# A change to a kernel

A Trainium2 kernel in raw Bass. Each change is traced through the code before it is run; then its result is given, and at the end why.

## The inputs

From the reference program:

~~~python
D_MODEL = 1024
BATCH = 1
SEQ = 128
DEPTH = 2
DEC_BATCH = 1
DEC_SEQ = 1024
PAST_LEN = 128
GRID_W = 64
EPS = 1e-6
N_BRANCH = 3
FN_WIDTH = D_MODEL // 4
FN_GROUPS = 4
POOL_WINDOWS = (2, 4, 8, 16)
POOL_WIDTH = D_MODEL // 4
POOL_GC = POOL_WIDTH // len(POOL_WINDOWS)
N_HEADS = 8
QK_NOPE = D_MODEL // 16
QK_ROPE = D_MODEL // 32
V_DIM = D_MODEL // 16
Q_RANK = D_MODEL // 4
KV_RANK = D_MODEL // 8
ATT_WIDTH = N_HEADS * V_DIM
ROPE_THETA = 10000.0
Q_BLOCK = 128
IN_SIZES = (FN_WIDTH, FN_WIDTH, POOL_WIDTH, POOL_WIDTH, Q_RANK, KV_RANK, QK_ROPE, ATT_WIDTH, N_BRANCH * D_MODEL)
IN_WIDTH = sum(IN_SIZES)
kernel_name = "hybrid_fourier_pool_mla_diffusion_step"
_drawn_inputs = setup_inputs
def setup_inputs(seed: int = 0) -> dict:
    key = jax.random.key(seed)
    ks = jax.random.split(key, 24)
    f32 = jnp.float32
    def nrm(k, shape, s):
        return jax.random.normal(k, shape, f32) * s
    return {
        'x_prompt': nrm(ks[0], (BATCH, SEQ, D_MODEL), 1.0),
        'x_sample': nrm(ks[1], (DEC_BATCH, DEC_SEQ, D_MODEL), 1.0),
        'cache_ckv': nrm(ks[2], (DEC_BATCH, DEPTH, PAST_LEN, KV_RANK), 1.0),
        'cache_krope': nrm(ks[3], (DEC_BATCH, DEPTH, PAST_LEN, QK_ROPE), 1.0),
        'c': nrm(ks[4], (DEC_BATCH, D_MODEL), 1.0),
        'c_ctx': nrm(ks[5], (D_MODEL,), 1.0),
        'norm_g': 1.0 + nrm(ks[6], (DEPTH, D_MODEL), 0.02),
        'w_mod': nrm(ks[7], (DEPTH, D_MODEL, 3 * D_MODEL), 0.5 * D_MODEL ** -0.5),
        'b_mod': nrm(ks[8], (DEPTH, 3 * D_MODEL), 0.01),
        'w_in': nrm(ks[9], (DEPTH, D_MODEL, IN_WIDTH), D_MODEL ** -0.5),
        'pool_w': nrm(ks[10], (DEPTH, len(POOL_WINDOWS), POOL_GC, POOL_GC), POOL_GC ** -0.5),
        'pool_scale': 1.0 + nrm(ks[11], (DEPTH, POOL_WIDTH), 0.02),
        'q_norm_g': 1.0 + nrm(ks[12], (DEPTH, Q_RANK), 0.02),
        'w_q_up': nrm(ks[13], (DEPTH, Q_RANK, N_HEADS * (QK_NOPE + QK_ROPE)), Q_RANK ** -0.5),
        'kv_norm_g': 1.0 + nrm(ks[14], (DEPTH, KV_RANK), 0.02),
        'w_kv_up': nrm(ks[15], (DEPTH, KV_RANK, N_HEADS * (QK_NOPE + V_DIM)), KV_RANK ** -0.5),
        'w_br_a': nrm(ks[16], (DEPTH, FN_WIDTH, D_MODEL), FN_WIDTH ** -0.5),
        'w_br_b': nrm(ks[17], (DEPTH, POOL_WIDTH, D_MODEL), POOL_WIDTH ** -0.5),
        'w_br_c': nrm(ks[18], (DEPTH, ATT_WIDTH, D_MODEL), ATT_WIDTH ** -0.5),
        'w_out': nrm(ks[19], (DEPTH, D_MODEL, D_MODEL), D_MODEL ** -0.5),
        'final_norm_g': 1.0 + nrm(ks[20], (D_MODEL,), 0.02),
    }
def setup_inputs(seed=0):
    import zlib
    import numpy as np
    out = dict(_drawn_inputs(seed))
    spreads = {}
    factors = {'cache_ckv': 8.0,
     'cache_krope': 8.0,
     'norm_g': 2.944,
     'b_mod': 3.979,
     'pool_scale': 8.0,
     'q_norm_g': 8.0,
     'w_q_up': 2.746,
     'kv_norm_g': 2.918,
     'final_norm_g': 2.947}
    for name, (base, spread) in spreads.items():
        noise = np.random.default_rng([zlib.crc32(name.encode()), seed]).standard_normal(out[name].shape)
        drawn = base * np.exp(spread * noise) if base else spread * noise
        out[name] = __import__('jax').numpy.asarray(drawn.astype(out[name].dtype))
    for name, factor in factors.items():
        out[name] = (out[name] * factor).astype(out[name].dtype)
    return out
~~~

## The kernel

This version passes the check below. Parts that the changes do not touch are left out, as marked.

~~~python
import numpy as np
from concourse import mybir
from concourse.alu_op_type import AluOpType as ALU
F32 = mybir.dt.float32
F32R = mybir.dt.float32r
ACT = mybir.ActivationFunctionType
AX = mybir.AxisListType
P = 128
D = 1024
DEPTH = 2
SEQ = 128
LAT = 1024
PAST = 128
TOK = LAT + SEQ
TT = TOK // P
KF = D // P
CH = 384
NCH = TOK // CH
CT = CH // P
HEADS = 8
NOPE, ROPE, VDIM = 64, 32, 64
QR, KVR = 256, 128
KEYS = LAT + PAST + SEQ
KS = KEYS // P
# ... lines 25 to 27 left out
COL_AIN, COL_AZ, COL_BIN, COL_BZ, COL_Q, COL_KV, COL_CZ, COL_G = 0, 256, 512, 768, 1024, 1280, 1440, 1952
LATENT = QR + KVR + 32
TOK_UNITS = tuple((COL_AIN + P * i, P) for i in range(2)) + tuple((COL_Q + P * i, min(P, LATENT - P * i)) for i in range(4))
# ... lines 31 to 34 left out
KVW = 224
def make_tables():
# ... lines 37 to 77 left out
    for g, w in enumerate(WINDOWS):
        rows = slice(64 * (g % 2), 64 * (g % 2) + 64)
        for e, (start, length) in enumerate(((0, LAT), (LAT - PAD, LAT), (0, SEQ), (SEQ - PAD, SEQ))):
# ... lines 81 to 83 left out
            edge[rows, g // 2, e] = w / (hi - lo + 1.0)
    return {"seq_dft": seq_dft, "chan_dft": chan, "rope_rows": rope_rows, "q_scale": q_scale,
            "edge": edge, "ident": np.eye(P), "vec_zero": np.zeros((P, 2, P))}
def bank_plan():
    phases = []
# ... lines 89 to 96 stand in the diff
        add(l, "feat", 0, 6, 3 * len(FEAT_COLS))
        add(l, "turn", 0, 6, 14)
        add(l, "pool", 6, 2, 6)
        add(l, "val", 6, 2, KS)
        add(l, "seq", 6, 2, 12)
# ... lines 102 to 113 left out
        if l + 1 < DEPTH:
            add(l + 1, "norm", 6, 2, NCH * KF)
# ... lines 116 to 118 left out
        plan[key] = (first, banks, [used[first + i] for i in range(banks)])
        for i in range(banks):
            used[first + i] += len(range(i, count, banks))
    return plan
GATE_ROWS = 17
# ... lines 124 to 130 stand in the diff
def later_item(n):
    n0 = later(GATE_ROWS)[0]
    return ("later", n) if n < n0 else ("last", n - n0)
TILES = HEADS * TT
GROUPS = 5
K_CHUNKS = ((0, 512), (512, 1024), (1024, 1280))
# ... lines 137 to 190 left out
def hybrid_step(nc, x_prompt, x_sample, cache_ckv, cache_krope, c, c_ctx, norm_g, w_mod, b_mod, w_in,
# ... lines 192 to 198 left out
        def put(self, name, shape, dt=F32):
            t = nc.alloc_sbuf_tensor_at(name, [P] + shape, dt, offset=self.at)
            self.at += (4 * int(np.prod(shape)) + 31) // 32 * 32
            assert self.at <= self.end, name
            return t
# ... lines 204 to 212 left out
    ident = const.put("ident", [P])
# ... lines 214 to 236 left out
    modT = const.put("modT", [2, 24, 2])
    scaleT = const.put("scaleT", [KF, 2])
    vecT = const.put("vecT", [84])
    silu_c = const.put("silu_c", [KF, 2])
# ... lines 241 to 257 left out
    bs = region("br").put("split_br", [4, 2, KF, P], F32R)
    wlat = Region(starts["br"][0] + 4 * 2 * 2 * KF * P, SZ_BR + SZ_WS).put("split_latent", [2, KF, LATENT], F32R)
    raw = region("raw").put("raw", [4, KF, P])
    r = region("xy")
    XH = r.put("xn_high", [KF, TOK], F32R)
    XL = r.put("xn_low", [KF, TOK], F32R)
# ... lines 264 to 277 left out
    atok = r.put("fourier_in", [TT, 256])
    qlat = r.put("qlat", [TT, QR])
    kvk = r.put("kvk", [KS, KVW])
# ... lines 281 to 298 left out
    xhat = r.put("xhat", [CT, D])
# ... lines 300 to 304 left out
    prod = r.put("products", [2, CH])
    wbr_at = r.at
    wbr = r.put("branch_weights", [2, 4, P])
    wbr_high = r.put("branch_weights_high", [2, 4, P], F32R)
# ... lines 309 to 315 stand in the diff
        if name not in sems:
            sems[name] = nc.alloc_semaphore(name)
        return sems[name]
    bank_full = [S(f"bank_full{b}") for b in range(8)]
    bank_free = [S(f"bank_free{b}") for b in range(8)]
# ... lines 321 to 323 left out
    def item(l, phase, n):
        first, banks, start = plan[(l, phase)]
        return first + n % banks, start[n % banks] + n // banks
    def pe_takes(pe, l, phase, n):
        b, use = item(l, phase, n)
        if use:
            pe.wait_ge(bank_free[b], use)
        return b
    def filled(eng, l, phase, n):
        b, use = item(l, phase, n)
        eng.wait_ge(bank_full[b], use + 1)
        return b
    def read_out(eng, l, phase, n):
        b, use = item(l, phase, n)
        eng.wait_ge(bank_free[b], use + 1)
    units = []
    unit_at = {}
    def unit(key, srcs, split, release):
        unit_at[key] = len(units)
        units.append((srcs, split, release))
# ... lines 344 to 347 left out
    def split_unit(key, srcs, dest, release):
        nonlocal n_split
        unit(key, srcs, n_split, None)
        split_plan.append((unit_at[key], dest, last_in.get(dest)))
        last_in[dest] = release
# ... lines 353 to 364 stand in the diff
        for u in range(3 * KF):
            for uu in {0: (0, 1), 1: ()}.get(u, (u,)):
                split_unit(("gate", l, uu), [(0, KF, wcols(w_in, l, COL_G + (uu // KF) * D + (uu % KF) * P))],
                           uu % 2, (l, "gate", 3 * uu + 2))
                if uu < 2:
                    in_place[unit_at[("gate", l, uu)]] = uu
            for n in (later(u) if l == 0 else ()):
                lm, m = LATER[n]
                unit(("later", n), [(0, KF, wcols(w_mod, lm, m * P))], None, (16 * (n + 1),))
        for u in range(8):
            split_unit(("out", l, u), [(0, KF, wcols(w_out, l, u * P))], (0, 1, 2, 3, 4, 5, 0, 1)[u],
# ... lines 376 to 392 left out
    split_k = {key: split_no[n] for key, n in unit_at.items() if n in split_no}
# ... lines 394 to 405 left out
    def load_units(sp, lo, hi):
        for n in range(lo, hi):
            srcs = units[n][0]
            if n >= 4:
                _, k, release = units[n - 4]
                if k is not None:
                    sp.wait_ge(S("split_low"), k + 1)
                elif len(release) == 1:
                    sp.wait_ge(S("mod_sum"), release[0])
                else:
                    filled(sp, *release)
            for k0, k1, src in srcs:
                sp.dma_start(raw_unit(n)[:, k0:k1, :], src).then_inc(raw_in[n % 4], 16)
# ... lines 419 to 425 left out
    def rows_arrived(eng, ch, times):
        eng.wait_ge(S(f"rows_in{ch}"), 16 * CT * times)
    def low_done(eng, n):
        eng.wait_ge(S("xn_low_even"), (n + 1) // 2)
        if n // 2:
            eng.wait_ge(S("xn_low_odd"), n // 2)
    Y_PIECES = [(ch, j) for ch in range(NCH) for j in range(KF - 1)] + [(ch, KF - 1) for ch in range(NCH)]
    def y_low_done(eng, l, ch):
        eng.wait_ge(S("y_low"), NCH * KF * l + (18, 22, 24)[ch])
# ... lines 435 to 439 left out
    def _(sp):
        sp.dma_start(ident[:], tab["ident"]).then_inc(S("ident_in"), 16)
        for row, src in ((0, b_mod[0].rearrange("(r p) -> r p", p=P)), (24, b_mod[1].rearrange("(r p) -> r p", p=P)),
                         (48, norm_g.rearrange("l (r p) -> (l r) p", p=P)),
                         (64, pool_scale.rearrange("l (r p) -> (l r) p", p=P)),
                         (68, c.rearrange("a (r p) -> (a r) p", p=P)),
                         (76, c_ctx.rearrange("(r p) -> r p", p=P))):
            sp.dma_start(vec_rows[row:row + src.shape[0], :], src).then_inc(S("vec_in"), 16)
# ... lines 448 to 472 stand in the diff
            sp.dma_start(gkv_rows[:], kv_norm_g[l:l + 1, :].broadcast_to([P, KVR])).then_inc(S("small_in"), 16)
            sp.dma_start(wq_raw[:], w_q_up[l].rearrange("(k p) n -> p k n", p=P)).then_inc(S("small_in"), 16)
            sp.dma_start(wkv[:], w_kv_up[l]).then_inc(S("small_in"), 16)
            sp.dma_start(rope[:], tab["rope_rows"]).then_inc(S("small_in"), 16)
            sp.dma_start(kvk[:, 8, 0:KVR], cache_ckv[0, l]).then_inc(S("small_in"), 16)
            for off in (128, 160, 192):
                sp.dma_start(kvk[:, 8, off:off + ROPE], cache_krope[0, l]).then_inc(S("small_in"), 16)
# ... lines 480 to 488 left out
            sp.dma_start(new_ckv[0, l], kvk[:, 9, 0:KVR]).then_inc(S("stored"), 16)
            sp.dma_start(new_krope[0, l], kvk[:, 9, KVR:KVR + ROPE]).then_inc(S("stored"), 16)
# ... lines 491 to 523 left out
            for t in range(TT):
# ... lines 525 to 528 left out
                sp.dma_start(H[:, t, :], src).then_inc(S(f"rows_in{t // CT}"), 16)
            if l + 1 == DEPTH:
                sp.dma_start(finalB[:], final_norm_g.rearrange("(a d) -> a d", a=1).broadcast_to([P, D])).then_inc(S("final_in"), 16)
            hi = unit_at[("tok", l + 1, 3)] + 1 if l + 1 < DEPTH else len(units)
            load_units(sp, unit_at[("out", l, 4)], hi)
            if l + 1 < DEPTH:
                for t in range(TT):
                    sp.wait_ge(S("rows_added"), 4 * TT * l + 3 * TT + t + 1)
                    sp.dma_start(rows_mid[:, t, :], H[:, t, :]).then_inc(S(f"mid_out{t // CT}"), 16)
# ... lines 538 to 545 left out
    def _(act):
        a = nc.scalar
        def split_high(key):
            k = split_k[key]
            n, dest, free_after = split_plan[k]
            arrived(act, n)
            if free_after:
                filled(act, *free_after)
            a.activation(split_dest(dest)[:, 0], raw_unit(n), ACT.Copy).then_inc(S("split_high"), 1)
        def squares(l, ch, out=xhat):
            if l and out is not xhat:
                act.wait_ge(S("rows_added"), 4 * TT * l)
            if l * NCH + ch:
                act.wait_ge(S("roots"), l * NCH + ch)
            for tt in range(CT):
                t = ch * CT + tt
                if tt and out is not xhat:
                    act.wait_ge(S("squares"), (l * NCH + ch) * CT + tt)
                if l == 0:
                    rows_arrived(act, ch, 1)
                else:
                    act.wait_ge(S("rows_added"), 4 * TT * (l - 1) + 3 * TT + t + 1)
                a.activation(out[:, tt, :] if out is xhat else out, H[:, t, :], ACT.Square, accum_out=ssq[:, tt:tt + 1])\
                    .then_inc(S("squares"), 1)
        def roots(l, ch):
            act.wait_ge(S("mean_sq"), l * NCH + ch + 1)
            a.activation(root[:], ssq[:], ACT.Sqrt).then_inc(S("roots"), 1)
        def norm_values(l, ch, f0, f1):
            for f in range(f0, f1):
                n = ch * KF + f
# ... lines 576 to 583 stand in the diff
                                       bias=modT[:, l % 2, f, cond:cond + 1], scale=scaleT[:, f, cond:cond + 1])
                    if i == len(parts) - 1:
                        ins.then_inc(bank_free[b], 1)
        read_out(act, 0, "vec", 0)
        for cond in range(2):
# ... lines 589 to 626 stand in the diff
                if u == 1:
                    act.wait_ge(S("lat_mean"), l + 1)
                    a.activation(lat_root[:], lat_ssq[:], ACT.Sqrt).then_inc(S("lat_root"), 1)
                if 1 <= u < 9:
                    split_high(("feat", l, u + 1))
                for ch in range(NCH):
                    b = filled(act, l, "feat", 3 * u + ch)
                    if u < 2:
                        if ch == 0:
                            act.wait_ge(S("pads"), l + 1)
                        for cond, c0, c1 in cond_parts(ch):
                            o = SAMPLE0 + ch * CH if cond == 0 else PROMPT0 - c0
# ... lines 639 to 644 left out
                    ins.then_inc(bank_free[b], 1)
            act.wait_ge(S("parked"), 16 * 6 * (l + 1))
            for n in range(6):
                b = filled(act, l, "turn", 4 + n)
                kt, ch = n // 3, n % 3
                a.activation(qhatT[:, kt, ch * CH:(ch + 1) * CH], PS[:, b, 0:CH], ACT.Copy).then_inc(bank_free[b], 1)
            for s in range(KS):
                b = filled(act, l, "val", s)
                a.activation(V[:, s, :], PS[:, b, :], ACT.Copy).then_inc(bank_free[b], 1)
            for n in range(12):
                b = filled(act, l, "seq", n)
                a.activation(XR[:, n % 2, :, n // 2, :], PS[:, b, 0:256].rearrange("p (c m) -> p c m", c=2),
                             ACT.Copy).then_inc(bank_free[b], 1)
            def exps(m, c):
# ... lines 659 to 665 left out
                a.activation((P0, P1)[m % 2][:, c * CH:c * CH + w], PS[:, b, 0:w], ACT.Exp,
                             bias=negmax[:, m % 2:m % 2 + 1], accum_out=partsum[:, m % 2, c:c + 1])\
                    .then_inc(bank_free[b], 1)
# ... lines 669 to 689 left out
            def lift(hh, gr):
# ... lines 691 to 697 left out
                a.activation(mixed_out[rows, 0:w], PS[lows, b, 0:w], ACT.Copy).then_inc(S("lifted"), 1)
            def beside_high(kind, h, i):
                if kind == "q":
# ... lines 701 to 704 left out
                    a.activation(qT[:, h % 2, 0, sl], qtmp[:, i % 2, :], ACT.Copy).then_inc(S("q_high"), 1)
                elif kind == "k":
                    b = filled(act, l, "attn", attn[(kind, h, i)])
                    c0, c1 = K_CHUNKS[i]
                    a.activation(kT[0:NOPE, h % 2, 0, c0:c1], PS[0:NOPE, b, 0:c1 - c0], ACT.Copy)\
                        .then_inc(S("k_high"), 1)
            def values_high(pair, part):
# ... lines 712 to 718 left out
                a.activation(vh[:, k0:k1, 0:4:3, :], pair_values(pair, k0, k1), ACT.Copy).then_inc(S("v_high"), 1)
# ... lines 720 to 745 left out
            def branch_tile_high(k):
                a.activation(branch_high(k), BR[:, k, :], ACT.Copy).then_inc(S("br_high"), 1)
# ... lines 748 to 756 left out
            def y_high(ch, j):
# ... lines 758 to 762 left out
                a.activation(XH[:, j, sl], Y[:, j, sl], ACT.Copy).then_inc(S("y_high"), 1)
            for n in range(24):
# ... lines 765 to 778 left out
                for ch in range(NCH):
# ... lines 780 to 782 left out
                    a.activation(sig[:, ch, :], PS[:, b, 0:CH], ACT.Sigmoid).then_inc(bank_free[b], 1)
# ... lines 784 to 805 left out
            else:
                for ch in range(NCH):
                    act.wait_ge(S("roots"), DEPTH * NCH + ch)
                    squares(DEPTH, ch)
                    act.wait_ge(S("mean_sq"), DEPTH * NCH + ch + 1)
                    a.activation(root[:], ssq[:], ACT.Sqrt).then_inc(S("roots"), 1)
    @block.gpsimd
    def _(pool):
        g = nc.gpsimd
        def split_low(key):
            k = split_k[key]
            n, dest, _ = split_plan[k]
            pool.wait_ge(S("split_high"), k + 1)
            d = split_dest(dest)
            g.tensor_tensor(d[:, 1], raw_unit(n), d[:, 0].bitcast(F32), ALU.subtract).then_inc(S("split_low"), 1)
        def norm_low(l, ch, f0=0, f1=KF):
            for f in range(f0 + f0 % 2, f1, 2):
                n = l * NCH * KF + ch * KF + f
                pool.wait_ge(S("xn_high"), n + 1)
# ... lines 825 to 839 stand in the diff
                ins = g.memset(binp[:, :, o:o + w], 0.0)
            ins.then_inc(S("pads"), 1)
            def pool_windows(kt, step):
                w = POOLW
                x = binp[:, kt, :]
                nw = l * 6 + 2 * kt + 2 * step
                if step == 0:
                    read_out(pool, l, "feat", 3 * kt + 2)
# ... lines 848 to 884 left out
            def gated(hh, gr):
# ... lines 886 to 894 left out
                g.tensor_tensor(x, sums, x, ALU.mult).then_inc(S("scaled"), 1)
                pool.wait_ge(S("scaled"), l * HEADS * GROUPS + G + 1)
                read_out(pool, l, "mixed", G)
                g.tensor_tensor(x, mixed_out[rows, 0:w], x, ALU.mult).then_inc(S("gated"), 1)
# ... lines 899 to 942 left out
            pool.wait_ge(S("split_low"), split_k[("out", l, 1)] + 1)
# ... lines 944 to 961 left out
    def _(dve):
        v = nc.vector
        def norm_factors(l, ch):
            gch = l * NCH + ch
            dve.wait_ge(S("squares"), CT * (gch + 1))
            v.tensor_scalar(ssq[:], ssq[:], 1.0 / D, EPS, ALU.mult, ALU.add).then_inc(S("mean_sq"), 1)
            dve.wait_ge(S("roots"), gch + 1)
            v.reciprocal(rinv[:], root[:]).then_inc(S("rinv"), 1)
            dve.wait_ge(S("rinv"), gch + 1)
        def norm_rows(ch):
            for tt in range(CT):
                v.tensor_scalar(xhat[:, tt, :], H[:, ch * CT + tt, :], rinv[:, tt:tt + 1], None, ALU.mult)\
                    .then_inc(S("xhat"), 1)
        def final_rows(ch):
# ... lines 976 to 978 left out
            for tt in range(CT):
                t = ch * CT + tt
                v.scalar_tensor_tensor(H[:, t, :], H[:, t, :], rinv[:, tt:tt + 1], finalB[:], ALU.mult,
                                       ALU.mult).then_inc(S("y_rows"), 1)
        def norm_dve(l, ch, f0=0, f1=KF):
            for f in range(f0, f1):
                n = ch * KF + f
                read_out(dve, l, "norm", n)
                if l and f == 0:
                    filled(dve, l - 1, "out", 3 * TT + ch * CT + CT - 1)
                sl = slice(ch * CH, (ch + 1) * CH)
                v.tensor_copy(XH[:, f, sl], vtmp[:, n % 3, :]).then_inc(S("xn_high"), 1)
                if f % 2:
                    dve.wait_ge(S("xn_high"), l * NCH * KF + n + 1)
                    v.tensor_tensor(XL[:, f, sl], vtmp[:, n % 3, :], XH[:, f, sl].bitcast(F32), ALU.subtract)\
                        .then_inc(S("xn_low_odd"), 1)
        def later_modulation(n):
# ... lines 996 to 999 left out
            v.tensor_reduce(mod_pair[:], PS[:, b, 0:2 * P].rearrange("p (c m) -> p c m", c=2), AX.X, ALU.add)\
                .then_inc(bank_free[b], 1)
# ... lines 1002 to 1004 left out
        def mod_products(n):
            nu = unit_at[("later", n)]
            arrived(dve, nu)
            for k in range(KF):
                for cond in range(2):
                    acc = mod_sums[:, n % 2, cond, :]
                    w = raw[:, nu % 4, k, :]
                    if k == 0:
                        v.tensor_scalar(acc, w, silu_c[:, k, cond:cond + 1], None, ALU.mult).then_inc(S("mod_sum"), 1)
                    else:
                        dve.wait_ge(S("mod_sum"), 16 * n + 2 * k + cond - 1)
                        v.scalar_tensor_tensor(acc, w, silu_c[:, k, cond:cond + 1], acc, ALU.mult, ALU.add)\
                            .then_inc(S("mod_sum"), 1)
        def scales(l):
            for cond in range(2):
                ins = v.scalar_tensor_tensor(scaleT[:, :, cond], modT[:, l % 2, 8:16, cond], 1.0,
                                             vecT[:, 48 + 8 * l:56 + 8 * l], ALU.add, ALU.mult)
            ins.then_inc(S("scale_ready"), 1)
# ... lines 1023 to 1052 stand in the diff
                dve.wait_ge(S("lat_ssq"), 18 * l + 2 * t + 1)
                v.tensor_tensor_reduce(squares[:, 0:KVR], kvk[:, s, 0:KVR], kvk[:, s, 0:KVR], 1.0, 0.0, ALU.mult,
                                       ALU.add, lat_ssq[:, TT + t:TT + t + 1]).then_inc(S("lat_ssq"), 1)
                dve.wait_ge(S("lat_ssq"), 18 * l + 2 * t + 2)
            v.tensor_scalar(lat_ssq[:, 0:TT], lat_ssq[:, 0:TT], 1.0 / QR, EPS, ALU.mult, ALU.add)
            v.tensor_scalar(lat_ssq[:, TT:2 * TT], lat_ssq[:, TT:2 * TT], 1.0 / KVR, EPS, ALU.mult, ALU.add)\
                .then_inc(S("lat_mean"), 1)
            kr = kvk[:, 0:8, KVR:KVR + ROPE]
            kr1 = kvk[:, 0:8, KVR + ROPE:KVR + 2 * ROPE]
# ... lines 1062 to 1067 left out
            v.tensor_tensor(kr1, kr, rope[:, 0], ALU.mult).then_inc(S("rope_rot"), 1)
# ... lines 1069 to 1084 left out
            def head_weights(h):
# ... lines 1086 to 1088 left out
                c0 = h * (NOPE + ROPE)
# ... lines 1090 to 1114 left out
            for n in range(6):
# ... lines 1116 to 1120 left out
                v.scalar_tensor_tensor(x, PS[:, b, 0:CH], vecT[:, 64 + 2 * l + kt:65 + 2 * l + kt], x, ALU.mult, ALU.mult)\
                    .then_inc(bank_free[b], 1)
            filled(dve, l, "feat", 29)
            dve.wait_ge(S("parked"), 16 * 6 * (l + 1))
            for n in range(4):
                b = filled(dve, l, "turn", n)
                w = min(CH, KEYS - CH * n)
                v.tensor_copy(ckvT[:, CH * n:CH * n + w], PS[:, b, 0:w]).then_inc(bank_free[b], 1)
            ss, dd = dft_sd[:, 0:4, :], dft_sd[:, 4:8, :]
            half = 0.5 ** 0.5
            v.tensor_tensor(ss, atok[:, 0:4, :], atok[:, 4:8, :], ALU.add).then_inc(S("dft8"), 1)
            v.tensor_tensor(dd, atok[:, 0:4, :], atok[:, 4:8, :], ALU.subtract).then_inc(S("dft8"), 1)
            dve.wait_ge(S("dft8"), 8 * l + 2)
            v.tensor_tensor(atok[:, 0:2, :], ss[:, 0:2], ss[:, 2:4], ALU.add).then_inc(S("dft8"), 1)
            v.tensor_tensor(U[:, 4], ss[:, 0], ss[:, 2], ALU.subtract)
            v.tensor_tensor(U[:, 5], ss[:, 3], ss[:, 1], ALU.subtract)
            v.tensor_tensor(atok[:, 2], dd[:, 1], dd[:, 3], ALU.subtract).then_inc(S("dft8"), 1)
            v.tensor_tensor(atok[:, 3], dd[:, 1], dd[:, 3], ALU.add).then_inc(S("dft8"), 1)
# ... lines 1139 to 1142 left out
            v.scalar_tensor_tensor(U[:, 6], atok[:, 2], -half, dd[:, 0], ALU.mult, ALU.add).then_inc(S("dft8"), 1)
            v.scalar_tensor_tensor(U[:, 3], atok[:, 3], -half, dd[:, 2], ALU.mult, ALU.subtract).then_inc(S("dft8"), 1)
            v.scalar_tensor_tensor(U[:, 7], atok[:, 3], -half, dd[:, 2], ALU.mult, ALU.add).then_inc(S("dft8"), 1)
            for n in range(4):
# ... lines 1147 to 1155 left out
                ins.then_inc(bank_free[b], 1)
            def beside_dve(kind, h, i):
                b = filled(dve, l, "attn", attn[(kind, h, i)])
                if kind == "q":
# ... lines 1160 to 1163 left out
                    v.tensor_tensor(qtmp[:, i % 2, :], PS[:, b, 0:CH], q_scale[:, sl], ALU.mult).then_inc(bank_free[b], 1)
                elif kind == "k":
                    c0, c1 = K_CHUNKS[i]
                    dve.wait_ge(S("k_high"), (l * HEADS + h) * 3 + i + 1)
                    v.tensor_tensor(kT[0:NOPE, h % 2, 1, c0:c1], PS[0:NOPE, b, 0:c1 - c0],
                                    kT[0:NOPE, h % 2, 0, c0:c1].bitcast(F32), ALU.subtract).then_inc(bank_free[b], 1)
            for i in range(3):
                beside_dve("k", 0, i)
            for n in range(6):
# ... lines 1173 to 1185 left out
                ins.then_inc(bank_free[b], 1)
# ... lines 1187 to 1198 left out
            def turned_low(m, gg):
# ... lines 1200 to 1202 left out
                v.tensor_tensor(turned_place(m, gg, 1), PS[:, b, 0:n * P].rearrange("p (k c) -> p k c", k=n),
                                turned_place(m, gg, 0).bitcast(F32), ALU.subtract).then_inc(bank_free[b], 1)
# ... lines 1205 to 1213 left out
            def unmix(hh, gr):
# ... lines 1215 to 1220 left out
                v.tensor_tensor(mixed_out[rows, 0:w], PS[rows, b, 0:w], mixed_out[rows, 0:w], ALU.add)\
                    .then_inc(bank_free[b], 1)
# ... lines 1223 to 1244 left out
            def split_low_beside(key):
                k = split_k[key]
                n, dest, _ = split_plan[k]
                dve.wait_ge(S("split_high"), k + 1)
                dve.wait_ge(S("split_low"), k)
                d = split_dest(dest)
                v.tensor_tensor(d[:, 1], raw_unit(n), d[:, 0].bitcast(F32), ALU.subtract).then_inc(S("split_low"), 1)
            def y_low(ch, j):
                sl = slice(ch * CH, (ch + 1) * CH)
                dve.wait_ge(S("y_high"), l * NCH * KF + Y_PIECES.index((ch, j)) + 1)
# ... lines 1255 to 1260 left out
            def gated_product(u, ch):
# ... lines 1262 to 1271 left out
                v.tensor_tensor(dst, PS[:, b, 0:CH], sig[:, ch, :], ALU.mult).then_inc(bank_free[b], 1)
            for u in range(3 * KF):
# ... lines 1274 to 1280 left out
                if u == GATE_ROWS:
                    for n in range(4):
                        b = filled(dve, l, "gbc", n)
                        v.tensor_copy(gateB[:, n // 2, (n % 2) * 512:(n % 2) * 512 + 512], PS[:, b, :])\
                            .then_inc(bank_free[b], 1)
# ... lines 1286 to 1304 left out
            for p in range(4):
                for t in range(TT):
# ... lines 1307 to 1310 left out
                    v.tensor_tensor(tmpw[:, n % 2, :], PS[:, b, 0:256], gateB[:, int(t == 8), p * 256:(p + 1) * 256],
                                    ALU.mult).then_inc(bank_free[b], 1)
                    if l + 1 < DEPTH and p == 3:
# ... lines 1314 to 1316 left out
                        if t in NORM_IN_OUT:
                            norm_dve(l + 1, *NORM_IN_OUT[t])
                    if l + 1 == DEPTH and p == 3 and t in (4, 7):
                        final_rows((t - 4) // 3)
                if l == 0 and p == 0:
                    dve.wait_ge(S("mod_ready"), len(LATER))
                    scales(1)
            if l + 1 == DEPTH:
                final_rows(2)
    @block.tensor
    def _(pe):
        mm = nc.tensor.matmul
        def three_pass(out, wh, wl, xh, xl, first, last):
# ... lines 1330 to 1341 stand in the diff
            pe.wait_ge(S("mod_sum"), 16 * (n + 1))
            for cond in range(2):
                ins = nc.tensor.transpose(PS[:, b, cond * P:(cond + 1) * P], mod_sums[:, n % 2, cond, :], ident[:])
            ins.then_inc(bank_full[b], 1)
        def norm_turn(l, ch, f0, f1):
            if f0 == 0:
                pe.wait_ge(S("xhat"), 9 * l + CT * (ch + 1))
            for f in range(f0, f1):
                b = pe_takes(pe, l, "norm", ch * KF + f)
                for tt in range(CT):
                    ins = nc.tensor.transpose(PS[:, b, tt * P:(tt + 1) * P], xhat[:, tt, f * P:(f + 1) * P], ident[:])
                ins.then_inc(bank_full[b], 1)
        pe.wait_ge(S("ident_in"), 16)
# ... lines 1355 to 1383 stand in the diff
                weights = split_dest(split_plan[split_k[(phase, l, u)]][1])
                for k in range(KF):
                    ins = three_pass(PS[:, b, 0:CH], weights[:, 0, k, :], weights[:, 1, k, :], XH[:, k, sl],
                                     XL[:, k, sl], k == 0, k == KF - 1)
                ins.then_inc(bank_full[b], 1)
            def pool_products():
                pe.wait_ge(S("small_in"), SMALL * (l + 1))
                for n in range(6):
                    kt, ch = n // 3, n % 3
                    pe.wait_ge(S("pooled"), 4 * l + 2 * kt + 2)
                    b = pe_takes(pe, l, "pool", n)
# ... lines 1395 to 1397 left out
                    ins.then_inc(bank_full[b], 1)
            for u in range(10):
                if u == 8:
                    pool_products()
                pe.wait_ge(S("split_low"), split_k[("feat", l, u)] + 1)
# ... lines 1403 to 1405 left out
            def turn_keys(first, c0):
                for n in range(4):
# ... lines 1408 to 1410 left out
                    ins.then_inc(bank_full[b], 1)
            turn_keys(0, 0)
            for n in range(6):
# ... lines 1414 to 1417 left out
                ins.then_inc(bank_full[b], 1)
# ... lines 1419 to 1422 left out
            for s in range(KS):
                b = pe_takes(pe, l, "val", s)
                mm(PS[:, b, :], ckvT[:, s * P:(s + 1) * P], wv, start=True, stop=True).then_inc(bank_full[b], 1)
            pe.wait_ge(S("dft_in"), 32 * (l + 1))
            pe.wait_ge(S("dft8"), 8 * (l + 1))
            for n in range(12):
# ... lines 1429 to 1439 left out
                ins.then_inc(bank_full[b], 1)
            def beside_pe(kind, h, i):
# ... lines 1442 to 1449 left out
                else:
                    c0, c1 = K_CHUNKS[i]
                    ins = mm(PS[0:NOPE, b, 0:c1 - c0], wkv[:, h * P:h * P + NOPE], ckvT[:, c0:c1], start=True, stop=True)
                ins.then_inc(bank_full[b], 1)
# ... lines 1454 to 1458 left out
            for n in range(6):
# ... lines 1460 to 1472 left out
                ins.then_inc(bank_full[b], 1)
            def scores(m, c):
                h, j = divmod(m, TT)
                if j % CT == 0 and c == 0:
                    pe.wait_ge(S("q_low"), (l * HEADS + h) * 3 + j // CT + 1)
# ... lines 1478 to 1484 left out
                three_pass(PS[:, b, 0:P if j == 8 else CH], qT[:, u, 0, qs], qT[:, u, 1, qs], kT[:, u, 0, ks],
                           kT[:, u, 1, ks], True, True).then_inc(bank_full[b], 1)
            def turn(m, gg):
# ... lines 1488 to 1495 left out
                ins.then_inc(bank_full[b], 1)
            def mix(hh, gr, kts):
# ... lines 1498 to 1516 left out
                if last:
                    ins.then_inc(bank_full[b], 1)
# ... lines 1519 to 1522 left out
            def gate_high(ch):
                if ch == 0:
                    pe.wait_ge(S("split_low"), split_k[("gate", l, 0)] + 1)
# ... lines 1526 to 1531 left out
            def gate_low(ch):
# ... lines 1533 to 1536 left out
                ins.then_inc(bank_full[b], 1)
# ... lines 1538 to 1551 left out
            def gate_rows(n):
# ... lines 1553 to 1560 left out
                ins.then_inc(bank_full[b], 1)
            for u in range(3 * KF):
                for n in (later(u - 1) if l == 0 and u else ()):
                    mod_rows(n)
                pe.wait_ge(S("split_low"), split_k[("gate", l, u)] + 1)
# ... lines 1566 to 1581 left out
                for ch in range(NCH):
# ... lines 1583 to 1587 left out
                    ins.then_inc(bank_full[b], 1)
            for p in range(4):
                pe.wait_ge(S("split_low"), split_k[("out", l, 2 * p + 1)] + 1)
                w = (ws[:, 0:2], bs[:, 0:2], bs[:, 2:4], ws[:, 0:2])[p]
                for t in range(TT):
# ... lines 1593 to 1599 left out
                    ins.then_inc(bank_full[b], 1)
# ... lines 1601 to 1628 left out
~~~

## The check

Each version is built for the chip and then run in the instruction-level simulator with its race detector on. The run must end, and the outputs must be finite and agree with the reference within bounds. A version can fail by a data race, a semaphore race, a deadlock, NaN or inf, wrong values, a read of memory that it has not written, or a refusal by the build. The simulator fills memory that was never written with NaN and refuses most reads of bytes that still belong to an earlier tile.

## Change 1, to the kernel above

~~~diff
--- before.py
+++ after.py
@@ -89,8 +89,7 @@
     def add(layer, name, first, banks, count):
         phases.append(((layer, name), first, banks, count))
     add(0, "vec", 6, 1, 1)
-    add(0, "mod", 0, 6, 16)
-    add(0, "modt", 6, 1, 1)
+    add(0, "mod", 3, 3, 16)
     add(0, "norm", 6, 2, NCH * KF)
     for l in range(DEPTH):
         add(l, "tok", 0, 3, 2 * TT)
@@ -124,7 +123,16 @@
 BRANCH_TILES = ((0, 2), (2, 4), (4, 8))
 LATER = [(0, m) for m in range(16, 24)] + [(l, m) for l in range(1, DEPTH) for m in range(24)]
 NORM_IN_OUT = {5: (0, 0, 3), 6: (0, 3, 6), 7: (0, 6, 8)}
-NORM_IN_ROWS = {1: 1, 4: 2}
+NORM_IN_TOK = ({(1, 1): 2}, {(0, 1): 1, (0, 4): 2})
+MODS = [m for f in range(KF) for m in (f, KF + f)]
+TOK_ORDER = ([(0, t) for t in range(2 * CT)] + [(1, t) for t in range(CT)] + [(0, t) for t in range(2 * CT, TT)]
+             + [(1, t) for t in range(CT, TT)],
+             [(p, t) for p in range(2) for t in range(TT)])
+TURN_IN_MODS = {3: (0, 1), 4: (2, 3), 5: (4, 5), 6: (6,), 7: (7,)}
+TOK_IN_MODS = {5: (0,), 6: (1, 2), 7: (3, 4, 5, 6, 7)}
+DVE_IN_MODS = {3: (0,), 4: (1, 2), 5: (3, 4), 6: (5, 6), 7: (7,)}
+def tok_item(l, p, t):
+    return TOK_ORDER[l].index((p, t))
 def later(u):
     units = 3 * KF - 2
     return range(len(LATER) * min(u, units) // units, len(LATER) * min(u + 1, units) // units)
@@ -309,7 +317,6 @@
     wbr_low = Region(wbr_at, 4 * 2 * 4 * P).put("branch_weights_low", [2, 4, P], F32R)
     r = region("ws")
     vec_rows = r.put("vec_rows", [P])
-    mod_flat = r.put("mod_flat", [16, P])
     PS = nc.alloc_psum_tensor("ps", [P, 8, 512], F32)
     sems = {}
     def S(name):
@@ -353,12 +360,17 @@
         n_split += 1
     def wcols(w, l, c0, width=P):
         return w[l].rearrange("(k p) n -> p k n", p=P)[:, :, c0:c0 + width]
-    for m in range(16):
-        unit(("mod", 0, m), [(0, KF, wcols(w_mod, 0, m * P))], None, (0, "mod", m))
+    def tok_unit(l, u):
+        c0, width = TOK_UNITS[u]
+        split_unit(("tok", l, u), [(0, KF, wcols(w_in, l, c0, width))], 2 + u if u < 2 else 4 + u,
+                   (l, "tok", tok_item(l, int(u >= 2), TT - 1)))
+    for i, m in enumerate(MODS):
+        unit(("mod", 0, m), [(0, KF, wcols(w_mod, 0, m * P))], None, (0, "mod", i))
+        if i in (5, 7):
+            tok_unit(0, (i - 5) // 2)
     for l in range(DEPTH):
-        for u, (c0, width) in enumerate(TOK_UNITS):
-            split_unit(("tok", l, u), [(0, KF, wcols(w_in, l, c0, width))], 2 + u if u < 2 else 4 + u,
-                       (l, "tok", (TT if u < 2 else 2 * TT) - 1))
+        for u in range(0 if l else 2, len(TOK_UNITS)):
+            tok_unit(l, u)
         last_in[0] = (l, "tok", 2 * TT - 1)
         for u, c0 in enumerate(FEAT_COLS):
             split_unit(("feat", l, u), [(0, KF, wcols(w_in, l, c0))], 2 + u if u < 2 else u % 2, (l, "feat", 3 * u + 2))
@@ -448,25 +460,26 @@
         xs = x_sample[0].rearrange("(t p) d -> p t d", p=P)
         def load_rows(t):
             sp.dma_start(H[:, t, :], xs[:, t, :] if t < 8 else x_prompt[0]).then_inc(S(f"rows_in{t // CT}"), 16)
-        load_units(sp, 0, 6)
-        for t in range(CT):
+        load_units(sp, 0, 2)
+        load_rows(0)
+        load_rows(1)
+        load_units(sp, 2, 4)
+        load_rows(2)
+        load_units(sp, 4, unit_at[("tok", 0, 2)])
+        for t in range(CT, 2 * CT):
             load_rows(t)
-            load_units(sp, 6 + 3 * t, 9 + 3 * t)
-        load_units(sp, 15, unit_at[("tok", 0, 2)])
+        load_units(sp, unit_at[("tok", 0, 2)], unit_at[("tok", 0, 5)] + 1)
+        for t in range(2 * CT, TT):
+            load_rows(t)
         for dst, src in ((q_scale, "q_scale"), (edge, "edge"), (pool_mat, "vec_zero")):
             sp.dma_start(dst[:], tab[src]).then_inc(S("const_in"), 16)
-        for t in range(CT, 2 * CT):
-            load_rows(t)
-        load_units(sp, unit_at[("tok", 0, 2)], unit_at[("tok", 0, 4)])
-        for t in range(2 * CT, TT):
-            load_rows(t)
         for l in range(DEPTH):
             for ch in range(NCH):
                 low_done(sp, KF * ((l * NCH) + ch + 1))
                 sl = slice(ch * CH, (ch + 1) * CH)
                 sp.dma_start(park_hi[:, :, sl], XH[:, :, sl].bitcast(F32)).then_inc(S("parked"), 16)
                 sp.dma_start(park_lo[:, :, sl], XL[:, :, sl].bitcast(F32)).then_inc(S("parked"), 16)
-                if ch == 0:
+                if l and ch == 0:
                     load_units(sp, unit_at[("tok", l, 4)], unit_at[("tok", l, 5)] + 1)
             load_units(sp, unit_at[("feat", l, 0)], unit_at[("feat", l, 1)] + 1)
             sp.dma_start(gq_rows[:], q_norm_g[l:l + 1, :].broadcast_to([P, QR])).then_inc(S("small_in"), 16)
@@ -576,8 +589,10 @@
                 b = filled(act, l, "norm", n)
                 if n + l * NCH * KF >= 3:
                     low_done(act, l * NCH * KF + n - 2)
-                if f == 0:
-                    act.wait_ge(S("scale_ready"), l + 1)
+                if l == 0 and ch == 0:
+                    act.wait_ge(S("scale_ready"), f + 1)
+                elif l and f == 0:
+                    act.wait_ge(S("scale_ready"), KF + 1)
                 parts = cond_parts(ch)
                 for i, (cond, c0, c1) in enumerate(parts):
                     ins = a.activation(vtmp[:, n % 3, c0:c1], PS[:, b, c0:c1], ACT.Identity,
@@ -589,38 +604,49 @@
             a.activation(silu_c[:, :, cond], vecT[:, 68 + 8 * cond:76 + 8 * cond], ACT.Silu).then_inc(S("silu_c"), 1)
         squares(0, 0)
         roots(0, 0)
+        norm_values(0, 0, 0, 3)
         split_high(("tok", 0, 0))
-        norm_values(0, 0, 0, 4)
+        norm_values(0, 0, 3, 4)
         split_high(("tok", 0, 1))
         norm_values(0, 0, 4, KF)
         for l in range(DEPTH):
+            def tok_rows(p, t):
+                b = filled(act, l, "tok", tok_item(l, p, t))
+                if t % CT == 0:
+                    act.wait_ge(S("xhat"), 9 * l + (3 if p == 0 else 6 if l == 0 and t == 0 else 9))
+                if l and t == 0:
+                    for ch in ((1, 2) if p else (0,)):
+                        act.wait_ge(S(f"mid_out{ch}"), 16 * CT)
+                if p == 0:
+                    ins = a.activation(atok[:, t, :], PS[:, b, 0:256], ACT.Copy)
+                else:
+                    s = t if t < 8 else 9
+                    a.activation(qlat[:, t, :], PS[:, b, 0:QR], ACT.Copy)
+                    ins = a.activation(kvk[:, s, 0:LATENT - QR], PS[:, b, QR:LATENT], ACT.Copy)
+                ins.then_inc(bank_free[b], 1)
+            beside_squares = PS[:, 3:5, :].rearrange("p b n -> p (b n)")
             filled(act, l, "norm", KF - 1)
             squares(l, 1)
             roots(l, 1)
-            squares(l, 2, PS[:, 3:5, :].rearrange("p b n -> p (b n)"))
+            if l == 0:
+                for t in range(CT):
+                    tok_rows(0, t)
+                split_high(("tok", 0, 2))
+                split_high(("tok", 0, 3))
+                norm_values(0, 1, 0, KF)
+                split_high(("tok", 0, 4))
+                split_high(("tok", 0, 5))
+            squares(l, 2, beside_squares)
             roots(l, 2)
-            for p in range(2):
-                for t in range(TT):
-                    b = filled(act, l, "tok", p * TT + t)
-                    if t == 0:
-                        act.wait_ge(S("xhat"), 9 * l + (9 if p else 3))
-                        if l:
-                            for ch in ((1, 2) if p else (0,)):
-                                act.wait_ge(S(f"mid_out{ch}"), 16 * CT)
-                    if p == 0:
-                        ins = a.activation(atok[:, t, :], PS[:, b, 0:256], ACT.Copy)
-                    else:
-                        s = t if t < 8 else 9
-                        a.activation(qlat[:, t, :], PS[:, b, 0:QR], ACT.Copy)
-                        ins = a.activation(kvk[:, s, 0:LATENT - QR], PS[:, b, QR:LATENT], ACT.Copy)
-                    ins.then_inc(bank_free[b], 1)
-                    if p == 0 and t + 1 in NORM_IN_ROWS:
-                        norm_values(l, NORM_IN_ROWS[t + 1], 0, KF)
-                    if p == 0 and t in (2, 5):
-                        for u in ((2, 3) if t == 2 else (4, 5)):
-                            split_high(("tok", l, u))
-                    if p == 1 and t in (3, 5):
-                        split_high(("feat", l, t // 5))
+            for p, t in TOK_ORDER[l][CT if l == 0 else 0:]:
+                tok_rows(p, t)
+                if (p, t + 1) in NORM_IN_TOK[l]:
+                    norm_values(l, NORM_IN_TOK[l][p, t + 1], 0, KF)
+                if l and p == 0 and t in (2, 5):
+                    for u in ((2, 3) if t == 2 else (4, 5)):
+                        split_high(("tok", l, u))
+                if p == 1 and t in (3, 5):
+                    split_high(("feat", l, t // 5))
             if l:
                 act.wait_ge(S("rows_added"), 4 * TT * l)
             for u in range(10):
@@ -825,15 +851,17 @@
                 sl = slice(ch * CH, (ch + 1) * CH)
                 g.tensor_tensor(XL[:, f, sl], vtmp[:, (ch * KF + f) % 3, :], XH[:, f, sl].bitcast(F32),
                                 ALU.subtract).then_inc(S("xn_low_even"), 1)
+        norm_low(0, 0, 0, 3)
         split_low(("tok", 0, 0))
-        norm_low(0, 0, 0, 4)
         split_low(("tok", 0, 1))
         norm_low(0, 0, 4, KF)
         for l in range(DEPTH):
             for u in range(2, 6):
-                if u % 2 == 0:
+                if l and u % 2 == 0:
                     norm_low(l, u // 2)
                 split_low(("tok", l, u))
+                if l == 0 and u % 2:
+                    norm_low(l, u // 2)
             split_low(("feat", l, 0))
             split_low(("feat", l, 1))
             for i, (o, w) in enumerate(((0, PAD), (SAMPLE0 + LAT, 2 * PAD), (PROMPT0 + SEQ, PAD))):
@@ -1023,30 +1051,36 @@
         filled(dve, 0, "vec", 0)
         v.tensor_copy(vecT[:], PS[:, 6, 0:84]).then_inc(bank_free[6], 1)
         read_out(dve, 0, "vec", 0)
-        for m in range(16):
-            if m == 10:
+        for f in range(KF):
+            if f == 3:
                 norm_factors(0, 0)
                 norm_rows(0)
-            b = filled(dve, 0, "mod", m)
-            v.tensor_copy(mod_flat[0:2, m, :], PS[0:2, b, 0:P]).then_inc(bank_free[b], 1)
-        b = filled(dve, 0, "modt", 0)
-        v.tensor_tensor(modT[:, 0, 0:16, :], PS[:, b, 0:32].rearrange("p (m c) -> p m c", c=2),
-                        vecT[:, 0:16].unsqueeze(2).broadcast_to([P, 16, 2]), ALU.add).then_inc(bank_free[b], 1)
-        read_out(dve, 0, "modt", 0)
-        scales(0)
-        norm_dve(0, 0)
+            for i in (2 * f, 2 * f + 1):
+                m = MODS[i]
+                b = filled(dve, 0, "mod", i)
+                v.tensor_tensor(modT[:, 0, m, :], PS[:, b, 0:2], vecT[:, m:m + 1].broadcast_to([P, 2]), ALU.add)\
+                    .then_inc(bank_free[b], 1)
+            read_out(dve, 0, "mod", 2 * f + 1)
+            v.tensor_scalar(scaleT[:, f, :], modT[:, 0, KF + f, :], 1.0, vecT[:, 48 + f:49 + f], ALU.add, ALU.mult)\
+                .then_inc(S("scale_ready"), 1)
+            for ff in DVE_IN_MODS.get(f, ()):
+                norm_dve(0, 0, ff, ff + 1)
         for l in range(DEPTH):
             norm_factors(l, 1)
             norm_rows(1)
-            norm_factors(l, 2)
-            norm_dve(l, 1)
+            if l == 0:
+                norm_dve(l, 1)
+                norm_factors(l, 2)
+            else:
+                norm_factors(l, 2)
+                norm_dve(l, 1)
             norm_rows(2)
             norm_dve(l, 2)
             dve.wait_ge(S("small_in"), SMALL * (l + 1))
             dve.wait_ge(S("const_in"), 48 + 32 * l)
             for t in range(TT):
                 s = t if t < 8 else 9
-                read_out(dve, l, "tok", TT + t)
+                read_out(dve, l, "tok", tok_item(l, 1, t))
                 squares = rot_tmp[:].rearrange("p a b -> p (a b)")
                 v.tensor_tensor_reduce(squares, qlat[:, t, :], qlat[:, t, :], 1.0, 0.0, ALU.mult, ALU.add,
                                        lat_ssq[:, t:t + 1]).then_inc(S("lat_ssq"), 1)
@@ -1330,12 +1364,12 @@
             mm(out, wh, xh, start=first, stop=False)
             mm(out, wh, xl, start=False, stop=False)
             return mm(out, wl, xh, start=False, stop=last)
-        def mod_item(m):
-            b = pe_takes(pe, 0, "mod", m)
-            nu = unit_at[("mod", 0, m)]
+        def mod_item(i):
+            b = pe_takes(pe, 0, "mod", i)
+            nu = unit_at[("mod", 0, MODS[i])]
             arrived(pe, nu)
             for k in range(KF):
-                ins = mm(PS[0:2, b, 0:P], silu_c[:, k, :], raw[:, nu % 4, k, :], start=(k == 0), stop=(k == KF - 1))
+                ins = mm(PS[:, b, 0:2], raw[:, nu % 4, k, :], silu_c[:, k, :], start=(k == 0), stop=(k == KF - 1))
             ins.then_inc(bank_full[b], 1)
         def mod_rows(n):
             b = pe_takes(pe, 0, *later_item(n))
@@ -1355,29 +1389,46 @@
         pe.wait_ge(S("vec_in"), 16 * 6)
         nc.tensor.transpose(PS[:, 6, 0:84], vec_rows[0:84, :], ident[0:84, 0:84]).then_inc(bank_full[6], 1)
         pe.wait_ge(S("silu_c"), 2)
-        for m in range(16):
-            mod_item(m)
-        for m in range(10, 16):
-            read_out(pe, 0, "mod", m)
-        for m in range(16):
-            ins = nc.tensor.transpose(PS[:, 6, 2 * m:2 * m + 2], mod_flat[0:2, m, :], ident[0:2, 0:2])
-        ins.then_inc(bank_full[6], 1)
-        norm_turn(0, 0, 0, KF)
+        def tok_step(ch, k):
+            low_done(pe, KF * ch + k + 1)
+            for t in range(ch * CT, (ch + 1) * CT):
+                n = tok_item(0, 0, t)
+                b = pe_takes(pe, 0, "tok", n) if k == 0 else item(0, "tok", n)[0]
+                sl = slice(t * P, (t + 1) * P)
+                ins = three_pass(PS[:, b, 0:256], XH[:, k, sl], XL[:, k, sl], bs[:, 0:2, 0, k, :], bs[:, 0:2, 1, k, :],
+                                 k == 0, k == KF - 1)
+                if k == KF - 1:
+                    ins.then_inc(bank_full[b], 1)
+        for f in range(KF):
+            mod_item(2 * f)
+            mod_item(2 * f + 1)
+            for ff in TURN_IN_MODS.get(f, ()):
+                norm_turn(0, 0, ff, ff + 1)
+            for k in TOK_IN_MODS.get(f, ()):
+                if k == 0:
+                    pe.wait_ge(S("split_low"), split_k[("tok", 0, 1)] + 1)
+                tok_step(0, k)
+        for k in range(KF + 2):
+            if k < KF:
+                norm_turn(0, 1, k, k + 1)
+            if k >= 2:
+                tok_step(1, k - 2)
         for l in range(DEPTH):
-            for p in range(2):
-                pe.wait_ge(S("split_low"), split_k[("tok", l, 5 if p else 1)] + 1)
-                for t in range(TT):
-                    if p == 0 and t % CT == 0:
-                        low_done(pe, KF * (l * NCH + t // CT + 1))
-                    b = pe_takes(pe, l, "tok", p * TT + t)
-                    sl = slice(t * P, (t + 1) * P)
-                    out = PS[:, b, 0:LATENT if p else 256]
-                    for k in range(KF):
-                        wh, wl = (wlat[:, i, k, :] if p else bs[:, 0:2, i, k, :] for i in range(2))
-                        if p == 0 and t in NORM_IN_ROWS:
-                            norm_turn(l, NORM_IN_ROWS[t], k, k + 1)
-                        ins = three_pass(out, XH[:, k, sl], XL[:, k, sl], wh, wl, k == 0, k == KF - 1)
-                    ins.then_inc(bank_full[b], 1)
+            for p, t in TOK_ORDER[l][2 * CT if l == 0 else 0:]:
+                if t == 0:
+                    pe.wait_ge(S("split_low"), split_k[("tok", l, 5 if p else 1)] + 1)
+                if p == 0 and t % CT == 0:
+                    low_done(pe, KF * (l * NCH + t // CT + 1))
+                n = tok_item(l, p, t)
+                b = pe_takes(pe, l, "tok", n)
+                sl = slice(t * P, (t + 1) * P)
+                out = PS[:, b, 0:LATENT if p else 256]
+                for k in range(KF):
+                    wh, wl = (wlat[:, i, k, :] if p else bs[:, 0:2, i, k, :] for i in range(2))
+                    if (p, t) in NORM_IN_TOK[l]:
+                        norm_turn(l, NORM_IN_TOK[l][p, t], k, k + 1)
+                    ins = three_pass(out, XH[:, k, sl], XL[:, k, sl], wh, wl, k == 0, k == KF - 1)
+                ins.then_inc(bank_full[b], 1)
             def columns(phase, l, u, ch, n):
                 b = pe_takes(pe, l, phase, n)
                 sl = slice(ch * CH, (ch + 1) * CH)
~~~

### Trace

1. Hunks in order.
- `bank_plan`: "mod" goes from banks 0-5 to `add(0, "mod", 3, 3, 16)`, banks 3-5; "modt" is dropped.
- Tables: `NORM_IN_TOK`, `MODS`, `TOK_ORDER`, `TURN_IN_MODS`, `TOK_IN_MODS`, `DVE_IN_MODS`, `tok_item` replace `NORM_IN_ROWS`.
- `mod_flat` is removed from SBUF.
- Units: mods in `MODS` order, with tok units 0 and 1 inserted after i = 5 and i = 7; this moves `raw` slots (n % 4) and releases.
- SP: a new load order of units and rows.
- ACT `norm_values`: `scale_ready` is waited for per f.
- ACT: `norm_values(0, 0, 0, 3)` now precedes the first `split_high`; `tok_rows` is a helper, and layer 0 has its own order.
- Pool: `norm_low(0, 0, 0, 3)` now precedes `split_low(("tok", 0, 0))`; layer 0 alternates otherwise.
- DVE: modulation goes straight to `modT`, one `scaleT` column per f, `norm_dve` between mods.
- PE `mod_item`: operands swapped, output `PS[:, b, 0:2]`.
- PE: turns and tok steps run inside the mod loop; layer 0 follows `TOK_ORDER`.

2. Mod matmul shapes. `mm(PS[:, b, 0:2], raw[:, nu % 4, k, :], silu_c[:, k, :], ...)` has stationary [128, 128] and moving [128, 2], so the output is [128, 2]. All are F32, in SBUF for inputs and PSUM for output. Each item starts with `start=(k == 0)` and has its bank to itself until it is read. MODS = 0, 8, 1, 9, ..., 7, 15. DVE reads `PS[:, b, 0:2]` plus `vecT[:, m:m + 1]` into `modT[:, 0, m, :]`; the scale then takes `modT[:, 0, KF + f, :]`, whose m = 8 + f was item 2f + 1. `read_out(dve, 0, "mod", 2 * f + 1)` orders that read. Values and shapes hold.

3. Bank counts. "mod" on banks 3, 4, 5 has 6, 5 and 5 uses. Item 0 is bank 3 use 0, item 3 is bank 3 use 1 and waits for `bank_free[3]` >= 1, item 15 is bank 3 use 5. DVE frees each once. "norm" starts on bank 6 with use 1, because vec used it once, and on bank 7 with use 0. This closes.

4. Unit numbering by hand. `units` starts empty, which fits the older `load_units(sp, 15, ...)` after fifteen mods.
- i = 0..5 give units 0..5.
- `if i in (5, 7): tok_unit(0, (i - 5) // 2)` at i = 5 gives tok 0 as unit 6.
- i = 6, 7 give units 7, 8.
- tok 1 is unit 9.
- i = 8 is unit 10, i = 9 is unit 11, and i = 15 is unit 17.
Tok 0 is the first split unit, so its k is 0.

5. Loading. `load_units` handles unit n >= 4 by the release of unit n - 4. Unit 8 waits for unit 4, mod item 4, at PE f = 2: fine. Unit 9 waits for item 5: fine. Unit 10 waits for unit 6, a split unit: `sp.wait_ge(S("split_low"), k + 1)` is `split_low >= 1`. So item 8 is not loaded until tok 0 has been split into both parts. Who raises `split_low` first? Pool's `split_low(("tok", 0, 0))`; the DVE's `split_low_beside` stands in the later part of a layer and itself waits for an earlier `split_low` count.

6. Can that split happen before item 8? Pool's program now begins
`norm_low(0, 0, 0, 3)`
`split_low(("tok", 0, 0))`.
The first call has f = 0 and 2. For f = 2 it waits for `xn_high >= 3`. The split then waits for `split_high >= 1`. ACT's program is `norm_values(0, 0, 0, 3)` and then `split_high(("tok", 0, 0))`, so ACT must first complete its waits for norm items 0, 1 and 2. Item 2 requires `filled(act, l, "norm", 2)`, that is, bank 6 at its third fill (vec, norm 0, norm 2).

7. When does PE fill norm item 2? The PE loop does `mod_item(2 * f)`, `mod_item(2 * f + 1)`, then `TURN_IN_MODS.get(f, ())`.
- f = 0, 1, 2: items 0..5, no turns.
- f = 3: items 6, 7 (units 7, 8), then norm turns 0 and 1.
- f = 4: `mod_item(8)`, `mod_item(9)`, only then turns 2 and 3.
`mod_item(8)` has `nu = unit_at[("mod", 0, MODS[8])]`, MODS[8] = 4, unit 10, and `arrived(pe, nu)`. The body of `arrived` is left out, but it must wait for the data that only SP's DMA of unit 10 brings.

8. Follow the circle. PE at item 8 waits for unit 10's data. SP has not issued that DMA because `split_low` is 0. Pool has not split because ACT's `split_high` is 0. ACT stands in `norm_values` at f = 2, waiting for norm item 2. PE issues that transpose after item 8. Could another engine break it? SP is in order inside `load_units(sp, 4, unit_at[("tok", 0, 2)])` and has no other route to unit 10. No count reaches 1 some other way.

9. The second circle through DVE. At f = 3 the DVE does `norm_factors(0, 0)`, `norm_rows(0)`, items 6 and 7, and `norm_dve(0, 0, 0, 1)`. At f = 4 it waits for `filled` on item 8 before norm_dve 1 and 2. So `xn_high` stays at 1, and Pool's f = 2 low part, needing 3, stops ahead of the split as well. Either circle alone is enough.

10. Could the state before that already be out of order or stuck? `norm_rows(0)` needs squares of rows 0..2; SP issues rows 0 and 1 after units 0, 1 and row 2 after units 2, 3, without waits. ACT f = 0 needs `scale_ready >= 1`, raised at DVE f = 0. The first turns need `xhat >= 3`, given by DVE before items 6 and 7. PE may fill items 6 and 7 (banks 3 and 4, uses 2) once items 3 and 4 are read. All of this proceeds, so the stop is at item 8.

11. Remaining places, briefly. `squares(0, 2, beside_squares)` writes banks 3 and 4 after ACT has passed `scale_ready` 8, so item 15 is read by then; the next PE use, feat, first waits for a bank 0 tok read that ACT does after `roots(0, 2)`. `norm_rows(1)` follows squares of chunk 1, which follow `filled(act, l, "norm", KF - 1)`, so `xhat` is already turned. `norm_rows(2)` follows `norm_dve(0, 1)`, whose read-outs imply the chunk 1 turns are over. `tok_step(1, ...)` takes items 3..5 on banks 0..2 after ACT reads items 0..2. These are ordered but lie beyond the stop.

12. Weighing. The cycle PE item 8, SP unit 10, `split_low` 1, ACT norm 2, PE turn 2 rests on fixed program order and on semaphore counts, not on timing. It is certain on every schedule and comes before any of the later code. No earlier illegal operand or race was found. The forecast is a deadlock during the modulation of layer 0.

Verdict before the run: it deadlocks (chance of passing: 3 in 100).

### Result

The version deadlocked.

~~~text
DeadlockException: Deadlock detected!
simulate(): machine quiescent with 61 timeline(s) still parked — deadlock:
  core 0 I-13576: parked on SemWait { wait: SyncWait { sync_type: semaphore, id: 118, ant_name: Some("raw_in2"), wait_mode: sem_ge_imm, wait_value: Some(48), wait_reg: None }, receive_overhead_ns: 29 }
  core 0 I-155: parked on SemWait { wait: SyncWait { sync_type: semaphore, id: 123, ant_name: Some("split_low"), wait_mode: sem_ge_imm, wait_value: Some(1), wait_reg: None }, receive_overhead_ns: 0 }
  core 0 I-4946: parked on SemWait { wait: SyncWait { sync_type: semaphore, id: 174, ant_name: Some("xn_high"), wait_mode: sem_ge_imm, wait_value: Some(3), wait_reg: None }, receive_overhead_ns: 35 }
[cut]
~~~

## Trying a fix

Steps 6 to 9 name it: "raw_in2" 48 is PE at unit 10, "split_low" 1 SP, "xn_high" 3 Pool. `split_high` and `split_low` of tok 0 must precede norm piece 2 on ACT and Pool; pieces 0 and 1, turned at f = 3, may stay ahead.

~~~diff
--- before.py
+++ after.py
@@ -605,7 +605,7 @@
         squares(0, 0)
         roots(0, 0)
-        norm_values(0, 0, 0, 3)
+        norm_values(0, 0, 0, 2)
         split_high(("tok", 0, 0))
-        norm_values(0, 0, 3, 4)
+        norm_values(0, 0, 2, 4)
         split_high(("tok", 0, 1))
         norm_values(0, 0, 4, KF)
@@ -852,6 +852,7 @@
                 g.tensor_tensor(XL[:, f, sl], vtmp[:, (ch * KF + f) % 3, :], XH[:, f, sl].bitcast(F32),
                                 ALU.subtract).then_inc(S("xn_low_even"), 1)
-        norm_low(0, 0, 0, 3)
+        norm_low(0, 0, 0, 1)
         split_low(("tok", 0, 0))
+        norm_low(0, 0, 2, 3)
         split_low(("tok", 0, 1))
         norm_low(0, 0, 4, KF)
~~~

Tok 0 now needs only turns 0 and 1 and `xn_high` 1, all supplied at f = 3, so unit 10 loads. Unit 13 needs tok 1, whose split follows norm pieces 2 and 3 on ACT and `xn_high` 3 on Pool, all supplied at f = 4, before item 11. No count or buffer changes. The remaining risk is a race or wait in the later, never reached layer 0 order; its printed waits appear to close. Chance of passing: 83 in 100.

The patched version passed the check.

The patched version passed in the simulator (it was not run on a chip), so the stop is gone and the rest of layer 0's new order completes there. The patch cures the fault: both splitting engines reach tok 0 without turn 2. It gives up only norm piece 2's place ahead of tok 0's split, on ACT and on Pool. No run tested the two hunks apart.

## Why change 1 failed

A split unit holds its load slot until `split_low` counts it, so nothing that either splitting engine does first may wait for work that stands behind the next load into that slot or behind the use of that load. The rule comes from the code's own waits. Before the change all sixteen mod units came ahead of the tok units, so none of those sixteen loads waited for a split.

In-order issue is a chip property as well (only PE's weight loads may move ahead), and the Trainium skill's "Debugging Trainium Hangs" names unsatisfiable waits as a cause, so a chip would hang (not run).

The trace in hindsight. Steps 5 to 9 decided it. One statement is false: step 8's "Pool has not split because ACT's `split_high` is 0". Pool is parked earlier, before it reaches that wait, as step 9 says. The ACT circle of steps 6 to 8 holds in the code, though the printed part of the message has no ACT wait. Step 7 relied on the left-out body of `arrived`; the parked load wait settles that. The patched version bears out step 11's order only as far as its run goes.

To carry over. When split units are interleaved into a ring of load slots that another engine's work depends on, list which later unit reuses each split unit's slot. Then check that nothing ahead of the split, on either splitting engine, waits for work that stands, by data or by an engine's program order, behind the load or the use of that later unit. Here turn 2 does not read mod item 8; PE only issues it afterwards.
